# A change to a kernel

A Trainium2 kernel in raw Bass. Each change is traced through the code before it is run; then its result is given, and at the end why.

## The inputs

From the reference program:

~~~python
D_MODEL = 1024
BATCH = 1
SEQ = 512
DEPTH = 2
N_A_LAYERS = DEPTH // 2
N_B_LAYERS = DEPTH - N_A_LAYERS
EPS = 1e-6
A_HEADS = 8
A_DK = 128
A_DV = 256
A_QK_W = A_HEADS * A_DK
A_V_W = A_HEADS * A_DV
A_CONV_CH = 2 * A_QK_W + A_V_W
A_IN_W = A_CONV_CH + A_V_W + 2 * A_HEADS
CONV_W = 4
CHUNK = 64
B_Q_HEADS = 32
B_KV_HEADS = 4
B_GROUP = B_Q_HEADS // B_KV_HEADS
B_HD = 64
B_W = B_Q_HEADS * B_HD
B_KV_W = B_KV_HEADS * B_HD
WINDOW = 128
BLOCK = 128
N_BUCKETS = 32
MAX_DIST = 128
DEPTH_2 = 1
N_META = 16
D_MIX = D_MODEL
M_HEADS = 4
M_HEAD_DIM = (D_MIX // 2) // M_HEADS
M_WIDTH = M_HEADS * M_HEAD_DIM
F_HEADS = 8
F_HEAD_DIM = (D_MIX - M_WIDTH) // F_HEADS
F_WIDTH = F_HEADS * F_HEAD_DIM
Q_BLOCK = 128
PROJ_SIZES = (M_WIDTH, M_WIDTH, M_WIDTH, M_WIDTH, M_HEADS, M_HEADS, F_WIDTH, F_WIDTH, F_WIDTH, F_HEADS)
PROJ_DIM = 4 * M_WIDTH + 2 * M_HEADS + 3 * F_WIDTH + F_HEADS
PEER_HEADS = 8
N_KEYS = 128
N_EXPERTS = N_KEYS * N_KEYS
PEER_TOPK = 16
PEER_QDIM = 256
def setup_inputs(seed=0):
    out = dict(first_inputs(seed))
    for name, value in second_inputs(seed + 1).items():
        if name != "x":
            out[name + "_2"] = value
    return out
def setup_inputs(seed=0):
    import zlib
    import numpy as np
    out = dict(_drawn_inputs(seed))
    spreads = {}
    factors = {'a_norm': 2.738,
     'a_o_gain': 4.501,
     'kv_norm': 8.0,
     'k_gain': 8.0,
     'b_norm': 8.0,
     'b_q_gain': 8.0,
     'b_sinks': 64.0,
     'norm_mix_2': 20.936,
     'b_igate_2': 64.0,
     'm_out_norm_2': 64.0,
     'f_q_norm_2': 51.681,
     'f_k_norm_2': 55.971,
     'norm_ffn_2': 64.0,
     'conv_qk_2': 5.828,
     'peer_u_2': 2.865}
    for name, (base, spread) in spreads.items():
        noise = np.random.default_rng([zlib.crc32(name.encode()), seed]).standard_normal(out[name].shape)
        drawn = base * np.exp(spread * noise) if base else spread * noise
        out[name] = __import__('jax').numpy.asarray(drawn.astype(out[name].dtype))
    for name, factor in factors.items():
        out[name] = (out[name] * factor).astype(out[name].dtype)
    return out
~~~

## The kernel

This version passes the check below. Parts that the changes do not touch are left out, as marked.

~~~python
from contextlib import ExitStack, contextmanager, nullcontext
import numpy as np
import concourse.bass as bass
from concourse import mybir
F32 = mybir.dt.float32
U32 = mybir.dt.uint32
F32R = mybir.dt.float32r
ACT = mybir.ActivationFunctionType
ALU = mybir.AluOpType
AX = mybir.AxisListType
P = 128
D = 1024
KD = D // P
T = 512
# ... lines 15 to 17 left out
HA, DK, DV = 8, 128, 256
QKV_TILES = (2 * HA * DK + HA * DV) // P
HB, KVB, HD = 32, 4, 64
# ... lines 21 to 23 left out
HF, DF = 8, 64
# ... lines 25 to 28 left out
C_ONES, C_HALVES, C_LE, C_LEVEL = 0, 128, 256, 384
# ... lines 30 to 40 left out
V_FQK = 42
# ... lines 42 to 69 left out
class Chain:
    def __init__(self, eng, sem, base=0):
        self.eng, self.sem, self.base, self.n = eng, sem, base, 0
# ... lines 73 to 76 left out
class Marks:
    def __init__(self, eng, sem):
        self.eng, self.sem, self.n = eng, sem, 0
# ... lines 80 to 85 left out
class Core:
    def __init__(self, nc, stack):
        self.nc, self.stack = nc, stack
    shared = None
    def keep(self, name, shape, dt=F32):
        return self.stack.enter_context(self.nc.sbuf_tensor(name, shape, dt))
# ... lines 92 to 97 left out
    def stage(self):
        return ExitStack() if self.shared is None else nullcontext(self.shared[0])
    def open_block(self, ctx):
        return ctx.enter_context(self.nc.Block()) if self.shared is None else self.shared[1]
def sb(nc, ctx, name, shape, dt=F32, side=None):
    return ctx.enter_context(nc.sbuf_tensor(name, shape, dt, side=side))
def sb_parts(nc, ctx, name, shape, side=None):
# ... lines 105 to 113 left out
def stage_load(nc, core, a):
    loaded = nc.alloc_semaphore("loaded")
# ... lines 116 to 128 left out
        def _(dve):
            nc.vector.memset(core.eps[:, 0:1], EPS)
            nc.vector.memset(core.eps[:, 1:2], 64 * EPS)
def stage_norm(nc, core, tag, tiles, gain, h_t, natural=None, whole=None):
    sem = lambda n: nc.alloc_semaphore(f"{tag}_{n}")
    squared, meaned, rooted, scaled, turned, stored, hi_ready, split, own_squared = map(sem, (
# ... lines 135 to 143 left out
        ps = banks(nc, ctx, f"{tag}_ps", 4)
        block = core.open_block(ctx)
# ... lines 146 to 176 left out
        def _(pool):
            for i, (x, rows, _c) in enumerate(tiles):
                pool.wait_ge(meaned, i + 1)
                nc.gpsimd.tensor_tensor(ss[0:rows, 2, i:i + 1], ss[0:rows, 1, i:i + 1],
                                        core.c[0:rows, C_MHALF:C_MHALF + 1], ALU.pow).then_inc(rooted, 1)
# ... lines 182 to 229 left out
class Weights:
    def __init__(self, w, kt, n0=None, chunks=None, groups=None):
        self.view, self.n0, self.groups, self.parts = w_view(w, kt), n0, groups, kt // 4
        self.k, self.n = (KD, 256) if groups is None else (4, 512)
        self.chunks = chunks if groups is None else len(groups) * self.parts
    def source(self, c):
        if self.groups is None:
            return self.view[:, :, bass.ds(self.n0 + 256 * c, 256)]
        group, part = divmod(c, self.parts)
# ... lines 239 to 241 left out
class Ring:
    def __init__(self, nc, core, plan):
        self.raw, self.raw_at = [], []
        for b in range(2):
            self.raw.append(core.keep(f"weights_raw{b}", [P, 2048]))
            self.raw_at.append(nc.sbuf_base - 2048 * 4)
        self.loaded = [nc.alloc_semaphore(f"weights_loaded{b}") for b in range(2)]
        self.plan, self.at, self.filled = plan, -1, 0
# ... lines 250 to 259 left out
class Split:
    POOL = 512
    def __init__(self, nc, core, ctx, tag, shared_opening=False):
        self.nc, self.ring, self.w = nc, core.ring, core.ring.take()
        self.base = self.ring.filled
        self.after = self.ring.plan[self.ring.at + 1] if self.ring.at + 1 < len(self.ring.plan) else None
        self.hi, self.lo = ([sb(nc, ctx, f"{tag}_w_{part}{b}", [P, 2048], F32R) for b in range(2)] for part in ("hi", "lo"))
        self.hi_ready, self.ready = nc.alloc_semaphore(f"{tag}_w_hi"), nc.alloc_semaphore(f"{tag}_w_split")
        self.opened, self.opened_hi = (nc.alloc_semaphore(f"{tag}_w_opened"), nc.alloc_semaphore(f"{tag}_w_opened_hi")) if shared_opening else (None, None)
# ... lines 269 to 343 left out
        ps = banks(nc, ctx, f"{tag}_ps", 4)
        block = core.open_block(ctx)
        @block.sync
        def _(sp):
            split.loads(sp)
        @block.gpsimd
        def _(pool):
            split.split_lo(pool)
        @block.tensor
        def _(pe):
            products_t(nc, pe, split, h_t, spans, ps, done, free)
        @block.vector
        def _(dve):
            split.open_vector(dve)
            split.split_hi(dve, 0, 1)
            if pairs > 1:
                with dve.Fori(1, pairs) as i:
                    for b in range(2):
                        dve.wait_ge(done, i * 4 * ns + (b - 1) * 2 * ns)
                        split.split_hi(dve, i, b)
# ... lines 364 to 374 left out
def stage_proj_conv(nc, core, tag, h_t, taps, out, spans, width, shared_opening=True):
    done, free, conved, step, zeroed, activated = (
        nc.alloc_semaphore(f"{tag}_{n}") for n in ("product", "bank_free", "conved", "conv_step", "zeroed", "activated"))
# ... lines 378 to 383 left out
        ps = banks(nc, ctx, f"{tag}_ps", 4)
        block = core.open_block(ctx)
        @block.sync
        def _(sp):
            split.loads(sp)
        @block.gpsimd
        def _(pool):
            split.split_lo(pool)
        @block.tensor
        def _(pe):
            products_t(nc, pe, split, h_t, spans, ps, done, free)
# ... lines 395 to 439 left out
class UnitRows:
    def __init__(self, nc, core, ctx, qk):
        self.nc, self.core, self.qk = nc, core, qk
        self.inverse = sb(nc, ctx, "ur_inverse", [HA, 2, T], side="right")
        self.squared, self.summed, self.rooted, self.inverted, self.cast, self.scaled = (
            nc.alloc_semaphore(f"ur_{n}") for n in ("squared", "summed", "rooted", "inverted", "cast", "scaled"))
    def sums(self, sq):
        nc, core = self.nc, self.core
# ... lines 448 to 451 left out
            def _(act):
                for n in range(2 * HA):
                    if n >= 2:
                        act.wait_ge(self.summed, n - 1)
                    nc.scalar.activation(sq[:, n % 2, :], self.qk[:, n, :], ACT.Square).then_inc(self.squared, 1)
                for kind in range(2):
                    act.wait_ge(self.summed, HA * (kind + 1))
                    nc.scalar.activation(self.inverse[:, kind, :], ps[kind][0:HA, :], ACT.Sqrt, bias=core.eps[0:HA, 0:1]).then_inc(self.rooted, 1)
            @block.tensor
            def _(pe):
                for n in range(2 * HA):
                    kind, h = divmod(n, HA)
                    pe.wait_ge(self.squared, n + 1)
                    nc.tensor.matmul(ps[kind][0:HA, :], core.e[:, C_COLUMN + h * HA:C_COLUMN + (h + 1) * HA], sq[:, n % 2, :],
                                     start=(h == 0), stop=(h == HA - 1)).then_inc(self.summed, 1)
            @block.vector
            def _(dve):
                for kind in range(2):
                    dve.wait_ge(self.rooted, kind + 1)
                    nc.vector.reciprocal(self.inverse[:, kind, :], self.inverse[:, kind, :]).then_inc(self.inverted, 1)
    def scale(self):
        nc, core = self.nc, self.core
# ... lines 474 to 486 left out
            def _(dve):
                for n in range(2 * HA):
                    dve.wait_ge(self.cast, n + 1)
                    nc.vector.scalar_tensor_tensor(self.qk[:, n, :], self.qk[:, n, :], DK ** -0.5 if n < HA else 1.0, ps[n % 4][:, :],
                                                   ALU.mult, ALU.mult).then_inc(self.scaled, 1)
# ... lines 492 to 496 left out
def stage_delta_gates(nc, core, h_t, w, rows, cols):
    sem = lambda n: nc.alloc_semaphore(f"dg_{n}")
# ... lines 499 to 506 left out
        ps = banks(nc, ctx, "dg_ps", 2)
        block = core.open_block(ctx)
# ... lines 509 to 512 left out
        def _(sp):
            sp.wait_ge(zeroed, 1)
            sp.dma_start(wg[:, :, 0:8], wv[:, :, ab:ab + 8]).then_inc(loaded, 16)
            sp.dma_start(wg[:, :, 32:40], wv[:, :, ab + 8:ab + 16]).then_inc(loaded, 16)
# ... lines 517 to 567 left out
def stage_delta_chunks(nc, core, qk_in, v, rows, cols, ss):
    sem = lambda n: nc.alloc_semaphore(f"dc_{n}")
# ... lines 570 to 577 left out
    k_t = lambda h: qk_in[:, HA + h, :]
# ... lines 579 to 582 left out
    with core.stage() as ctx:
# ... lines 584 to 586 left out
        tb, tbg, kn, kd, wt, qd, qk, eg = (two(n) for n in ("tb", "tbg", "kn", "kd", "wt", "qd", "qk", "eg"))
        vn, vnew, st, junk = two("vn", TT * DV), two("vnew", DV), two("st", DV), two("junk", DV)
        ba, bb, bc, bd = (banks(nc, ctx, f"dc_p{n}", 2) for n in "abcd")
        block = core.open_block(ctx)
# ... lines 591 to 795 left out
    core = Core(nc, stack)
    core.c = core.keep("consts", [P, C_KEPT])
    core.v = core.keep("v128_sb", [P, V_WIDTH])
    core.x = core.keep("x_sb", [P, TT, D])
    core.eps = core.keep("eps_sb", [P, 2])
    core.ring = Ring(nc, core, weights_plan(a))
    return core
def open_early(nc, core, ctx):
    core.e = sb(nc, ctx, "early_consts", [P, C_EARLY])
    core.r = sb(nc, ctx, "c32_sb", [32, R_KEPT])
    core.ta = sb(nc, ctx, "taps_a_sb", [P, QKV_TILES, 4])
    core.tm = sb(nc, ctx, "taps_m_sb", [P, 2 * HM, 4])
def products_n(nc, pe, w, split, h_t, tiles, ps, c, free, done, spent, finished=None, h_ready=None):
    group, part = divmod(c, w.parts)
# ... lines 810 to 828 left out
def wait_spent(eng, w, c, nt, done, spent):
    group, part = divmod(c, w.parts)
# ... lines 831 to 840 left out
def stage_proj_n(nc, core, tag, h_t, tiles, engine, emit, whole=None):
    product, taken, spent, h_hi, h_split = (nc.alloc_semaphore(f"{tag}_{n}") for n in ("product", "taken", "spent", "h_hi", "h_split"))
# ... lines 843 to 848 left out
        ps = banks(nc, ctx, f"{tag}_ps", 8)
        block = core.open_block(ctx)
        @block.sync
        def _(sp):
            split.loads(sp)
        @block.gpsimd
        def _(pool):
            split.split_lo(pool)
        @block.tensor
        def _(pe):
            def free(u):
                if u >= 8:
                    pe.wait_ge(taken, u - 7)
            split.wait_opened(pe)
            for c in range(w.chunks):
                products_n(nc, pe, w, split, h_t, tiles, ps, c, free, product, spent, h_ready=None if whole is None else h_split)
# ... lines 865 to 876 left out
        def _(act):
            if whole is None:
                split.open_scalar(act)
            if engine == "scalar":
                take(act)
            else:
                split_hi(act)
        @block.vector
        def _(dve):
            if whole is not None:
                split_whole(nc, dve, whole, h_t, w.parts, h_hi, h_split)
            else:
                split.open_vector(dve)
            if engine == "scalar":
                split_hi(dve)
            else:
                take(dve)
X_COLS = [(P, i * P) for i in range(TT)]
def add_to_x(nc, core, width=512):
# ... lines 896 to 899 left out
def stage_delta_out(nc, core, whole, o, ss, gain, o_t):
    sem = lambda n: nc.alloc_semaphore(f"do_{n}")
    gain_loaded, spent, h_hi, h_split = map(sem, ("gain_loaded", "spent", "h_hi", "h_split"))
    meaned, rooted, product, gated, normed, mixed, step, turned, taken = map(
# ... lines 904 to 911 left out
        ps, pt = banks(nc, ctx, "do_ps", 6), banks(nc, ctx, "do_pt", 2)
        block = core.open_block(ctx)
# ... lines 914 to 916 left out
        def _(sp):
            sp.dma_start(gb[:, :], gain.partition_broadcast(P)).then_inc(gain_loaded, 16)
            split.loads(sp)
# ... lines 920 to 939 left out
        def _(pool):
            pool.wait_ge(meaned, 1)
            nc.gpsimd.tensor_tensor(rstd[:, 1, :], rstd[:, 0, :], core.c[:, C_MHALF:C_MHALF + 1].to_broadcast([P, TT * HA]),
                                    ALU.pow).then_inc(rooted, 1)
            split.split_lo(pool)
# ... lines 945 to 982 left out
def stage_shared_k(nc, core, kv, k_t):
    sem = lambda n: nc.alloc_semaphore(f"sk_{n}")
    squared, step, meaned, rooted, normed, turned, taken, gained = map(
        sem, ("squared", "step", "meaned", "rooted", "normed", "turned", "taken", "gained"))
    KW = KVB * HD
    with core.stage() as ctx:
        sq = sb(nc, ctx, "sk_sq", [P, TT, KW])
# ... lines 990 to 992 left out
        ps = banks(nc, ctx, "sk_ps", 4)
        block = core.open_block(ctx)
        @block.scalar
        def _(act):
            nc.scalar.activation(sq[:, :, :], kv[:, :, 0:KW], ACT.Square).then_inc(squared, 1)
        @block.gpsimd
        def _(pool):
            pool.wait_ge(meaned, 1)
            nc.gpsimd.tensor_tensor(r[:, 2, :], r[:, 1, :], core.c[:, C_MHALF:C_MHALF + 1].to_broadcast([P, TT * KVB]),
                                    ALU.pow).then_inc(rooted, 1)
        @block.tensor
        def _(pe):
            pe.wait_ge(normed, TT)
            for h in range(KVB):
                for i in range(TT):
                    last = nc.tensor.transpose(ps[h][:, i * P:(i + 1) * P], kn[:, i, h, :, :].rearrange("p a d -> p (a d)"),
                                               core.c[:, C_IDENT:C_IDENT + P])
                last.then_inc(turned, 1)
        @block.vector
        def _(dve):
            nc.vector.tensor_tensor(g[:, :], core.v[:, V_QGK:V_QGK + 1], core.v[:, V_QGK + 1:V_QGK + 2], ALU.mult).then_inc(gained, 1)
            dve.wait_ge(squared, 1)
            nc.vector.tensor_reduce(r[:, 0, :], sq[:, :, :].rearrange("p i (h d) -> p (i h) d", d=HD), AX.X, ALU.add).then_inc(step, 1)
            dve.wait_ge(step, 1)
            nc.vector.tensor_scalar(r[:, 1, :], r[:, 0, :], 1.0 / HD, EPS, ALU.mult, ALU.add).then_inc(meaned, 1)
            dve.wait_ge(rooted, 1)
# ... lines 1019 to 1022 left out
            dve.wait_ge(gained, 1)
            for h in range(KVB):
                dve.wait_ge(turned, h + 1)
                nc.vector.tensor_scalar(k_t[:, h, :], ps[h][:, :], g[:, 0:1], None, ALU.mult).then_inc(taken, 1)
def stage_head_scale(nc, core, tag, q_t, tiles, cols, out, bank=None):
    sem = lambda n: nc.alloc_semaphore(f"{tag}_{n}")
    squared, summed, rooted, inverted = map(sem, ("squared", "summed", "rooted", "inverted"))
    w = len(cols) * 2 * tiles
    with core.stage() as ctx:
        sq = sb(nc, ctx, f"{tag}_sq", [P, 2, T])
        rt = sb(nc, ctx, f"{tag}_rt", [P, w])
        ps = banks(nc, ctx, f"{tag}_ps", 1)[0] if bank is None else bank
        block = core.open_block(ctx)
        @block.scalar
        def _(act):
            for n in range(tiles):
                if n >= 2:
                    act.wait_ge(summed, n - 1)
                nc.scalar.activation(sq[:, n % 2, :], q_t[:, n, :], ACT.Square).then_inc(squared, 1)
            act.wait_ge(summed, tiles)
            nc.scalar.activation(rt[:, :], ps[:, 0:w], ACT.Sqrt, bias=core.eps[:, 1:2]).then_inc(rooted, 1)
        @block.tensor
        def _(pe):
            for n in range(tiles):
                pe.wait_ge(squared, n + 1)
                for i, c in enumerate(cols):
                    at = (i * tiles + n) * 2
                    last = nc.tensor.matmul(ps[:, at:at + 2], sq[:, n % 2, c:c + P], core.e[:, C_PAIR:C_PAIR + 2], start=True, stop=True)
                last.then_inc(summed, 1)
        @block.vector
        def _(dve):
            dve.wait_ge(rooted, 1)
            nc.vector.reciprocal(out.rearrange("p i h -> p (i h)"), rt[:, :]).then_inc(inverted, 1)
    return inverted
class Bias:
    def __init__(self, nc, core):
        self.nc, self.core = nc, core
        self.loaded, self.product, self.masked, self.stored, self.back, self.flipped, self.copied = (
            nc.alloc_semaphore(f"rb_{n}") for n in ("loaded", "product", "masked", "stored", "back", "flipped", "copied"))
    def rows(self, tables, rel_bias, scratch, room):
        nc, core = self.nc, self.core
# ... lines 1064 to 1068 left out
            def _(sp):
                sp.dma_start(rb[:, :], rel_bias).then_inc(self.loaded, 16)
                sp.dma_start(buckets[:, :], tables[:, R_KEPT:R_WIDTH]).then_inc(self.loaded, 16)
                sp.wait_ge(self.masked, 1)
                sp.dma_start(scratch, row[:, :]).then_inc(self.stored, 16)
            @block.tensor
            def _(pe):
                pe.wait_ge(self.loaded, 32)
                nc.tensor.matmul(ps[0:HB, 0:384], rb[:, :], buckets[:, 0:384], start=True, stop=True).then_inc(self.product, 1)
            @block.vector
            def _(dve):
                dve.wait_ge(self.product, 1)
                nc.vector.tensor_tensor(row[:, :], ps[0:HB, 0:384], buckets[:, 384:768], ALU.add).then_inc(self.masked, 1)
    def flip(self, scratch, shifted, bias):
        nc, core = self.nc, self.core
        with core.stage() as ctx:
# ... lines 1085 to 1105 left out
            def _(dve):
                for i in range(HB // 2):
                    dve.wait_ge(self.flipped, i + 1)
                    nc.vector.tensor_copy(bias[:, 2 * i:2 * i + 2, :], turn[i % 4][:, :].rearrange("p (h s) -> p h s", h=2)).then_inc(self.copied, 1)
def stage_window_attention(nc, core, q_t, k_t, kv, rq, bias, sinks, z):
    sem = lambda n: nc.alloc_semaphore(f"wa_{n}")
    (loaded, scored, biased, step, shifted, expd, sunk, turned, act_taken, dve_taken, mixed, weighted, gated) = map(sem, (
# ... lines 1113 to 1116 left out
    with core.stage() as ctx:
# ... lines 1118 to 1123 left out
        tp = banks(nc, ctx, "wa_tp", 2)
        po = banks(nc, ctx, "wa_po", 2)
        block = core.open_block(ctx)
# ... lines 1127 to 1129 left out
        def _(sp):
            sp.dma_start(snk[:, :], sinks.partition_broadcast(P)).then_inc(loaded, 16)
# ... lines 1132 to 1177 left out
        def _(act):
            def exp(u):
                s0 = first(U[u][0])
                act.wait_ge(shifted, u + 1)
                for e in range(4):
                    last = nc.scalar.activation(lg[:, u % 2, e, s0:256], lg[:, u % 2, e, s0:256], ACT.Exp,
                                                bias=col(u, 2, slice(e, e + 1)), accum_out=col(u, 4, slice(e, e + 1)))
# ... lines 1185 to 1203 left out
        def _(dve):
# ... lines 1205 to 1228 left out
            def take(u):
# ... lines 1230 to 1233 left out
                nc.vector.tensor_copy(pt[:, u % 2, 2:4, b0:2, :], tp[1][:, :].rearrange("p (e b t) -> p e b t", e=2, b=2)[:, :, b0:2, :]).then_inc(dve_taken, 1)
# ... lines 1235 to 1256 left out
        def _(pool):
            for u, (n, g) in enumerate(U):
                pool.wait_ge(weighted, u + 1)
                zz = z[:, n, g * 256:(g + 1) * 256]
                nc.gpsimd.tensor_tensor(zz, zz, tmp[:, u % 2, :], ALU.mult).then_inc(gated, 1)
def stage_turn(nc, core, tag, src, n, out):
    turned, taken = [nc.alloc_semaphore(f"{tag}_turned{i}") for i in range(2)], [nc.alloc_semaphore(f"{tag}_taken{i}") for i in range(2)]
    with core.stage() as ctx:
        ps = banks(nc, ctx, f"{tag}_ps", 4)
        block = core.open_block(ctx)
        @block.tensor
        def _(pe):
            for k in range(n):
                if k >= 4:
                    pe.wait_ge(taken[k % 2], k // 2 - 1)
                for i in range(TT):
                    last = nc.tensor.transpose(ps[k % 4][:, i * P:(i + 1) * P], src[:, i, k * P:(k + 1) * P], core.c[:, C_IDENT:C_IDENT + P])
                last.then_inc(turned[k % 2], 1)
        @block.scalar
        def _(act):
            for k in range(0, n, 2):
                act.wait_ge(turned[0], k // 2 + 1)
                nc.scalar.activation(out[:, k, :], ps[k % 4][:, :], ACT.Copy).then_inc(taken[0], 1)
        @block.vector
        def _(dve):
            for k in range(1, n, 2):
                dve.wait_ge(turned[1], k // 2 + 1)
                nc.vector.tensor_copy(out[:, k, :], ps[k % 4][:, :]).then_inc(taken[1], 1)
def delta_block(nc, core, a):
    with ExitStack() as ctx:
        qk = sb(nc, ctx, "qk_t", [P, 2 * HA, T])
# ... lines 1288 to 1309 left out
def window_block(nc, core, a, scratch):
    silu_to = lambda dst: (lambda c, i, product: nc.scalar.activation(dst[:, i, c * 512:(c + 1) * 512], product, ACT.Silu))
    with ExitStack() as ctx:
        q_t = sb(nc, ctx, "q_t", [P, HB * HD // P, T])
        with ExitStack() as c2:
            z = sb(nc, c2, "z", [P, TT, HB * HD])
            kv = sb(nc, c2, "kv", [P, TT, 2 * KVB * HD])
            k_t = sb(nc, c2, "k_t", [P, KVB, T])
# ... lines 1318 to 1330 left out
            with ExitStack() as c3:
                bias = sb(nc, c3, "bias", [P, HB, 256])
# ... lines 1333 to 1335 left out
                stage_window_attention(nc, core, q_t, k_t, kv, rq, bias, a["b_sinks"], z)
            stage_turn(nc, core, "tb", z, HB * HD // P, q_t)
        stage_proj_n(nc, core, "ob", None, X_COLS, "vector", add_to_x(nc, core), whole=q_t)
S_TILES = [(META, 0, 0)] + [(P, META + P * i, P * i) for i in range(TT)]
HALF2 = T2 // 2
MQ, MV, MO, MI, MF, FQ, FV, FF = 0, 1024, 1536, 2048, 2052, 2056, 3080, 3592
def stage_mix_gates(nc, core, h_t, w, mrow, acol, emcol, negc):
    sem = lambda n: nc.alloc_semaphore(f"mg_{n}")
    zeroed, loaded, product, vstep, astep, turned, cast, cast_taken, split = map(
        sem, ("zeroed", "loaded", "product", "vector_step", "scalar_step", "turned", "cast", "cast_taken", "weights_split"))
    G = GATE_COLS
    with core.stage() as ctx:
# ... lines 1348 to 1353 left out
        ps = banks(nc, ctx, "mg_ps", 2)
        pt = banks(nc, ctx, "mg_pt", 1)[0]
        pc = banks(nc, ctx, "mg_pc", 4)
        block = core.open_block(ctx)
        wv = w_view(w, KD)
        @block.sync
        def _(sp):
            sp.wait_ge(zeroed, 1)
            for dst, src, n in ((0, MI, HM), (32, MF, HM), (64, FF, HF)):
                with nc.allow_non_contiguous_dma("a few gate columns"):
                    sp.dma_start(wg[:, :, dst:dst + n], wv[:, :, src:src + n]).then_inc(loaded, 16)
        @block.tensor
        def _(pe):
            pe.wait_ge(split, 2)
            for half in range(2):
                for k in range(KD):
                    cols = slice(half * HALF2, (half + 1) * HALF2)
                    last = matmul_parts(nc, ps[half][0:G, 0:HALF2], (wp[0][:, k, :], wp[1][:, k, :]),
# ... lines 1372 to 1381 left out
            for u in range(2 * HF):
# ... lines 1383 to 1385 left out
                nc.tensor.matmul(pc[u % 4][:, 0:HALF2], core.r[0:HF, R_SEL + h * P:R_SEL + (h + 1) * P],
                                 nc8[:, half * HALF2:(half + 1) * HALF2], start=True, stop=True).then_inc(cast, 1)
        @block.scalar
        def _(act):
            act.wait_ge(vstep, 3)
            nc.scalar.activation(t[1][:, :], t[1][:, :], ACT.Exp, scale=-1.0).then_inc(astep, 1)
            act.wait_ge(astep, 1)
            nc.scalar.activation(t[1][:, :], t[1][:, :], ACT.Ln, bias=1.0).then_inc(astep, 1)
            act.wait_ge(vstep, 10)
            nc.scalar.activation(am[:, 1, :], am[:, 1, :], ACT.Exp, scale=-1.0).then_inc(astep, 1)
            for u in range(2 * HF):
                h, half = divmod(u, 2)
                act.wait_ge(cast, u + 1)
                nc.scalar.activation(negc[:, h, half * HALF2:(half + 1) * HALF2], pc[u % 4][:, 0:HALF2], ACT.Copy).then_inc(cast_taken, 1)
        @block.vector
        def _(dve):
# ... lines 1402 to 1406 left out
            for half in range(2):
                then(nc.vector.tensor_scalar(t[0][:, half * HALF2:(half + 1) * HALF2], ps[half][0:G, 0:HALF2], core.v[0:G, V_BI:V_BI + 1], None, ALU.add))
# ... lines 1409 to 1421 left out
def stage_mlstm(nc, core, qk, v, mrow, acol, nd):
    sem = lambda n: nc.alloc_semaphore(f"ml_{n}")
    cast, shifted, expd, masked, scored, weighted, mixed, taken = map(
# ... lines 1425 to 1429 left out
    N = len(S_TILES)
    with core.stage() as ctx:
# ... lines 1432 to 1434 left out
        po = banks(nc, ctx, "ml_po", 2)
        block = core.open_block(ctx)
        e = lambda h, j, a=0, n=None: ew[0:S_TILES[j][0], h % 2, offs[j] + a:offs[j] + (T - S_TILES[j][2] if n is None else a + n)]
        @block.tensor
        def _(pe):
            for h in range(HM):
                if h >= 2:
                    pe.wait_ge(shifted, N * (h - 1))
                nc.tensor.matmul(pm[h % 2][:, :], core.r[0:HM, R_SEL + h * P:R_SEL + (h + 1) * P], mrow[:, META:], start=True, stop=True).then_inc(cast, 1)
                for j, (rows, c, t0) in enumerate(S_TILES):
                    u = h * N + j
                    if u >= 4:
                        pe.wait_ge(weighted, u - 3)
                    nc.tensor.matmul(psc[u % 4][0:rows, 0:T - t0], qk[:, HM + h, c:c + rows], qk[:, h, META + t0:T2], start=True, stop=True).then_inc(scored, 1)
                for i in range(TT):
# ... lines 1450 to 1452 left out
                    pe.wait_ge(weighted, h * N + i + 2)
                    for j in range(i + 2):
                        rows, c, t0 = S_TILES[j]
                        last = nc.tensor.matmul(po[u % 2][:, 0:DM + 1], e(h, j, i * P - t0, P), v[0:rows, j, h, :], start=(j == 0), stop=(j == i + 1))
                    last.then_inc(mixed, 1)
        @block.vector
        def _(dve):
            for h in range(HM):
# ... lines 1461 to 1465 left out
                for j, (rows, c, t0) in enumerate(S_TILES):
                    u = h * N + j
# ... lines 1468 to 1473 left out
        def _(act):
            for h in range(HM):
                for j in range(N):
                    act.wait_ge(shifted, h * N + j + 1)
                    nc.scalar.activation(e(h, j), e(h, j), ACT.Exp, scale=-1.0).then_inc(expd, 1)
                for i in range(TT):
                    u = h * TT + i
                    act.wait_ge(mixed, u + 1)
                    nc.scalar.activation(nd[:, i, h, :], po[u % 2][:, 0:DM + 1], ACT.Copy).then_inc(taken, 1)
        @block.gpsimd
        def _(pool):
            for h in range(HM):
                for j in range(1, N):
                    pool.wait_ge(expd, h * N + j + 1)
                    nc.gpsimd.tensor_tensor(e(h, j, 0, P), e(h, j, 0, P), core.e[:, C_LE:C_LE + P], ALU.mult).then_inc(masked, 1)
class MlstmOut:
    STEPS = 9
    def __init__(self, nc, core, ctx, nd, emcol, so, gain, y):
        sem = lambda n: nc.alloc_semaphore(f"mo_{n}")
        self.nc, self.core, self.nd, self.emcol, self.so, self.gain = nc, core, nd, emcol, so, gain
        self.loaded, self.step, self.divided, self.squared, self.meaned, self.rooted = map(sem, ("loaded", "step", "divided", "squared", "meaned", "rooted"))
        self.gb = sb(nc, ctx, "mo_gain", [P, HM * DM])
        self.r = sb(nc, ctx, "mo_r", [P, 6, TT * HM])
        self.sq = sb(nc, ctx, "mo_sq", [P, TT, HM * DM])
# ... lines 1498 to 1501 left out
    def square(self, act):
        act.wait_ge(self.divided, 1)
        self.nc.scalar.activation(self.sq[:, :, :], self.ym, ACT.Square).then_inc(self.squared, 1)
    def root(self, pool):
        pool.wait_ge(self.meaned, 1)
        self.nc.gpsimd.tensor_tensor(self.r[:, 5, :], self.r[:, 4, :], self.core.c[:, C_MHALF:C_MHALF + 1].to_broadcast([P, TT * HM]),
                                     ALU.pow).then_inc(self.rooted, 1)
    def advance(self, dve, k):
# ... lines 1510 to 1518 left out
        elif k == 2:
            dve.wait_ge(self.step, 2)
            nc.vector.reciprocal(r[:, 2, :], r[:, 1, :]).then_inc(self.step, 1)
# ... lines 1522 to 1524 left out
        elif k == 4:
            dve.wait_ge(self.squared, 1)
            nc.vector.tensor_reduce(r[:, 3, :], self.sq[:, :, :].rearrange("p i (h d) -> p (i h) d", h=HM), AX.X, ALU.add).then_inc(self.step, 1)
# ... lines 1528 to 1530 left out
        elif k == 6:
            dve.wait_ge(self.rooted, 1)
            nc.vector.tensor_tensor(yh, yh, wide(5), ALU.mult).then_inc(self.step, 1)
        elif k == 7:
            dve.wait_ge(self.step, 5)
            dve.wait_ge(self.loaded, 16)
            nc.vector.tensor_tensor(ym, ym, self.gb[:, :].unsqueeze(1).to_broadcast([P, TT, HM * DM]), ALU.mult).then_inc(self.step, 1)
# ... lines 1538 to 1587 stand in the diff
        "scored", "biased", "step", "shifted", "expd", "turned_a", "turned_b", "scalar_taken", "vector_taken", "mixed", "weighted"))
    ident = core.c[:, C_IDENT:C_IDENT + P]
    U = [(h, i) for h in range(HF) for i in range(TT)]
    nb = lambda u: sum(1 for w in range(u + 1) if U[w][1] >= 2)
    with core.stage() as ctx:
        lg = sb(nc, ctx, "fa_lg", [P, 2, T2])
        pt = sb(nc, ctx, "fa_pt", [P, 2, 5, P])
        sm = sb(nc, ctx, "fa_sm", [P, 3, 4])
        sc = [banks(nc, ctx, f"fa_sc{e}", 2) for e in range(2)]
        tp = banks(nc, ctx, "fa_tp", 2)
# ... lines 1598 to 1604 stand in the diff
        @block.sync
        def _(sp):
            out.load(sp)
        @block.gpsimd
        def _(pool):
            out.root(pool)
        @block.tensor
        def _(pe):
# ... lines 1613 to 1619 stand in the diff
                for p in range(2):
                    last = nc.tensor.matmul(sc[p][u % 2][:, 0:hw], qk[half, h // 2, META + i * P:META + (i + 1) * P],
                                            qk[half, 4 + h // 2, p * hw:(p + 1) * hw], start=True, stop=True)
                last.then_inc(scored, 1)
            def turn(u):
# ... lines 1625 to 1628 left out
                for j in range(min(3, i + 2)):
                    rows, c, _t = S_TILES[j]
                    last = nc.tensor.transpose(tp[0][0:rows, j * P:(j + 1) * P], lg[:, u % 2, c:c + rows], ident)
                last.then_inc(turned_a, 1)
                if i >= 2:
                    if nb(u) > 1:
                        pe.wait_ge(dve_taken, nb(u) - 1)
                    for j in range(3, i + 2):
                        rows, c, _t = S_TILES[j]
                        last = nc.tensor.transpose(tp[1][:, (j - 3) * P:(j - 2) * P], lg[:, u % 2, c:c + rows], ident)
                    last.then_inc(turned_b, 1)
            def mix(u):
# ... lines 1641 to 1643 left out
                pe.wait_ge(act_taken, u + 1)
                if i >= 2:
                    pe.wait_ge(dve_taken, nb(u))
                for j in range(i + 2):
# ... lines 1648 to 1653 stand in the diff
                nc.tensor.matmul(po[n % 2][:, :], ident, core.e[:, C_LEVEL:C_LEVEL + 512], start=True, stop=True)
            turn(0)
            for u in range(len(U)):
                if u + 3 < len(U):
                    scores(u + 3)
                if u + 1 < len(U):
# ... lines 1660 to 1662 left out
        def _(act):
            def exp(u):
                i = U[u][1]
                act.wait_ge(shifted, u + 1)
                nc.scalar.activation(lg[:, u % 2, 0:width(i)], lg[:, u % 2, 0:width(i)], ACT.Exp, bias=col(u, 1), accum_out=col(u, 2)).then_inc(expd, 1)
            def take(u):
                act.wait_ge(turned_a, u + 1)
                if u >= 2:
                    act.wait_ge(mixed, u - 1)
# ... lines 1672 to 1677 stand in the diff
            for u in range(len(U)):
                if u + 2 < len(U):
# ... lines 1680 to 1686 stand in the diff
            own = Marks(dve, step)
            def logits(u):
                h, i = U[u]
                hw = width(i) // 2
# ... lines 1691 to 1709 left out
            def take(u):
                i = U[u][1]
                if i >= 2:
                    dve.wait_ge(turned_b, nb(u))
# ... lines 1714 to 1719 stand in the diff
            take(0)
            for u, (h, i) in enumerate(U):
                if u + 2 < len(U):
                    logits(u + 2)
                    shift(u + 2, top(u + 2, causal(u + 2)))
                dve.wait_ge(expd, u + 1)
                inverse = own.mark(nc.vector.reciprocal(col(u, 3), col(u, 2)))
                if u + 1 < len(U):
                    take(u + 1)
                own.after(inverse)
                dve.wait_ge(mixed, u + 1)
# ... lines 1731 to 1736 stand in the diff
    with ExitStack() as outer:
        xm, core.one = sb(nc, outer, "meta_sb", [META, D]), sb(nc, outer, "one_sb", [P, T2])
        tiles = [(xm[:, :], META, 0)] + [(core.x[:, i, :], P, META + i * P) for i in range(TT)]
        y = sb(nc, outer, "y", [P, TT, D])
        with ExitStack() as ctx:
# ... lines 1742 to 1744 left out
            vf = sb(nc, ctx, "vf", [P, 5, HF * DF])
# ... lines 1746 to 1751 left out
            with ExitStack() as c3:
# ... lines 1753 to 1755 left out
                    def _(sp):
                        sp.dma_start(xm[:, :], a["meta"]).then_inc(meta_loaded, 16)
                        sp.wait_ge(meta_loaded, 16)
                    @block.vector
                    def _(dve):
                        nc.vector.memset(vm[:, :, :, DM:DM + 1], 1.0)
                        nc.vector.memset(core.one[:, :], 1.0)
                stage_norm(nc, core, "n2", tiles, V_NORM2, h)
                stage_proj_conv(nc, core, "pm", h, core.tm, mqk, [(0, HALF2), (HALF2, HALF2)], T2)
                stage_proj_t(nc, core, "pf", h, fqk, [(0, HALF2), (HALF2, HALF2)])
# ... lines 1766 to 1771 left out
                stage_proj_n(nc, core, "po", h, [(P, META + i * P) for i in range(TT)], "scalar",
# ... lines 1773 to 1793 left out
class Query:
    STEPS = 2 * PH
    def __init__(self, nc, core, ctx, h, scores, keys, q):
        self.nc, self.ring, self.w, self.h, self.scores = nc, core.ring, core.ring.take(), h, scores
        self.base = self.ring.filled
        self.keys_loaded, self.product, self.copied, self.scored, self.kept = (
            nc.alloc_semaphore(f"qu_{n}") for n in ("keys_loaded", "product", "copied", "scored", "kept"))
        self.keys, self.q = keys, q
        self.qp, self.sp = banks(nc, ctx, "qu_qp", 2), banks(nc, ctx, "qu_sp", 2)
    def tiles(self, n):
        return range(1) if n < PH else range(1, TT)
    def loads(self, sp, keys):
        sp.dma_start(self.keys, keys).then_inc(self.keys_loaded, 16)
# ... lines 1807 to 1821 left out
    def dots(self, pe, n):
# ... lines 1823 to 1826 left out
        for m, tile in enumerate(self.tiles(n)):
            if n or m == 2:
                pe.wait_ge(self.kept, self.kepts(n, m))
            for j in range(2):
                last = nc.tensor.matmul(self.sp[m % 2][:, j * P + m // 2 * 2 * P:(j + 1) * P + m // 2 * 2 * P], self.q[:, j, m * P:(m + 1) * P],
                                        self.keys[:, 2 * (n % PH) + j, :], start=True, stop=True)
# ... lines 1833 to 1851 left out
class TopK:
    PIECES = 4
    HEADS = PH // PIECES
    def __init__(self, nc, core, ctx, scores, ids, gate, chosen):
        self.nc, self.core, self.scores, self.ids, self.gate, self.chosen = nc, core, scores, ids, gate, chosen
        self.step, self.shifted, self.expd, self.ids_ready, self.gated = (
            nc.alloc_semaphore(f"tk_{n}") for n in ("step", "shifted", "expd", "ids_ready", "gated"))
# ... lines 1859 to 1866 left out
        self.tp = sb(nc, ctx, "tk_tp", [P, n, TOPK], U32)
# ... lines 1868 to 1893 left out
    def choose(self, tile, p):
# ... lines 1895 to 1901 left out
        self.top16(n, self.cd, self.ts, self.tp)
        flat = self.tp[:, :, :].rearrange("p h k -> p (h k)")
# ... lines 1904 to 1916 left out
    def gates(self, dve, tile):
# ... lines 1918 to 1920 left out
        then(nc.vector.reciprocal(self.den[:, 1, :], self.den[:, 0, :]))
# ... lines 1922 to 1940 left out
HALF_PIECES = 2 * TopK.PIECES
def stage_experts(nc, core, dense, xn, h, gain, keys, ids, gate, chosen, dot, u_emb, v_emb, out):
    sem = lambda n: nc.alloc_semaphore(f"ex_{n}")
# ... lines 1944 to 1946 left out
    gained, dotted, gelud, weighed, spread, mixed, seeded, closed, copied, stored, gloaded, passed = map(sem, (
        "gained", "dotted", "gelud", "weighed", "spread", "mixed", "seeded", "closed", "copied", "stored", "gain_loaded", "wait_passed"))
    vector_mixed, weighted, act_step, hotted, scaled, built, evacuated, blocked, finished = map(sem, (
# ... lines 1950 to 1953 left out
    with core.stage() as ctx:
# ... lines 1955 to 1976 left out
        block = core.open_block(ctx)
# ... lines 1978 to 2046 left out
        def _(dve):
# ... lines 2048 to 2057 left out
            def half_piece(n):
                tile, part = n // HALF_PIECES + 1, n % HALF_PIECES
                if part % 2 == 0:
                    dve.wait_ge(query.kept, query.count(PH + (part // 2 + 1) * TopK.HEADS))
# ... lines 2062 to 2094 left out
            last.then_inc(gained, 1)
            dve.wait_ge(gained, 1)
# ... lines 2097 to 2130 left out
        def _(act):
# ... lines 2132 to 2136 left out
            def spread_slot(s):
# ... lines 2138 to 2144 left out
                nc.scalar.activation(diag[:, at, :], ident, ACT.Copy, scale=small[:, 1, at:at + 1]).then_inc(spread, 1)
# ... lines 2146 to 2159 left out
            def scale_hots(k, m):
# ... lines 2161 to 2164 left out
                last.then_inc(scaled, 1)
# ... lines 2166 to 2215 left out
        def _(pe):
# ... lines 2217 to 2239 left out
            def build_batch(k, m):
                g, at = BATCHES * k + m, first_built(k) + 1 + m
                pe.wait_ge(scaled, g + 1)
# ... lines 2243 to 2295 left out
        core = open_core(nc, stack, a)
# ... lines 2297 to 2299 left out
        for part in (lambda: delta_block(nc, core, a), lambda: window_block(nc, core, a, scratch), lambda: mixers(nc, core, a), lambda: peer(nc, core, a, out)):
# ... lines 2301 to 2343 left out
~~~

## The check

Each version is built for the chip and then run in the instruction-level simulator with its race detector on. The run must end, and the outputs must be finite and agree with the reference within bounds. A version can fail by a data race, a semaphore race, a deadlock, NaN or inf, wrong values, a read of memory that it has not written, or a refusal by the build. The simulator fills memory that was never written with NaN and refuses most reads of bytes that still belong to an earlier tile.

## Change 1, to the kernel above

~~~diff
--- before.py
+++ after.py
@@ -1538,50 +1538,48 @@
         else:
             dve.wait_ge(self.step, 6)
             nc.vector.tensor_tensor(ym, ym, self.so[:, :, :], ALU.mult)
-def stage_key_scale(nc, core, k_t, ps):
-    sem = lambda n: nc.alloc_semaphore(f"ks_{n}")
-    gained, squared, summed, rooted, inverted, scaled = map(sem, ("gained", "squared", "summed", "rooted", "inverted", "scaled"))
-    B = len(ps)
-    with core.stage() as ctx:
-        g = sb(nc, ctx, "ks_g", [P, 1])
-        sq = sb(nc, ctx, "ks_sq", [P, 4, HALF2])
-        rt = sb(nc, ctx, "ks_rt", [P, 4, HALF2])
-        block = core.open_block(ctx)
-        part = lambda u: k_t[:, u // 2, u % 2 * HALF2:(u % 2 + 1) * HALF2]
-        N = 8
-        @block.scalar
-        def _(act):
-            def root(u):
-                act.wait_ge(summed, u + 1)
-                if u >= 4:
-                    act.wait_ge(scaled, u - 3)
-                nc.scalar.activation(rt[:, u % 4, :], ps[u % B][:, 0:HALF2], ACT.Sqrt, bias=core.eps[:, 0:1], scale=1.0 / DF).then_inc(rooted, 1)
-            for u in range(N):
-                if u >= 4:
-                    act.wait_ge(summed, u - 3)
-                nc.scalar.activation(sq[:, u % 4, :], part(u), ACT.Square).then_inc(squared, 1)
-                if u:
-                    root(u - 1)
-            root(N - 1)
-        @block.tensor
-        def _(pe):
-            for u in range(N):
-                pe.wait_ge(squared, u + 1)
-                if u >= B:
-                    pe.wait_ge(rooted, u - B + 1)
-                nc.tensor.matmul(ps[u % B][:, 0:HALF2], core.e[:, C_HALVES:C_HALVES + P], sq[:, u % 4, :], start=True, stop=True).then_inc(summed, 1)
-        @block.vector
-        def _(dve):
-            nc.vector.tensor_tensor(g[:, :], core.v[:, V_FQK:V_FQK + 1], core.v[:, V_FQK + 1:V_FQK + 2], ALU.mult).then_inc(gained, 1)
-            dve.wait_ge(gained, 1)
-            for u in range(N):
-                dve.wait_ge(rooted, u + 1)
-                nc.vector.reciprocal(rt[:, u % 4, :], rt[:, u % 4, :]).then_inc(inverted, 1)
-                dve.wait_ge(inverted, u + 1)
-                nc.vector.scalar_tensor_tensor(part(u), part(u), g[:, 0:1], rt[:, u % 4, :], ALU.mult, ALU.mult).then_inc(scaled, 1)
-    return scaled
+class KeyScale:
+    N = 8
+    def __init__(self, nc, core, ctx, k_t, ps):
+        sem = lambda n: nc.alloc_semaphore(f"ks_{n}")
+        self.nc, self.core, self.ps = nc, core, ps
+        self.gained, self.squared, self.summed, self.rooted, self.inverted, self.scaled = map(sem, ("gained", "squared", "summed", "rooted", "inverted", "scaled"))
+        self.g = sb(nc, ctx, "ks_g", [P, 1])
+        self.sq = sb(nc, ctx, "ks_sq", [P, 4, HALF2])
+        self.rt = sb(nc, ctx, "ks_rt", [P, self.N, HALF2])
+        self.part = lambda u: k_t[:, u // 2, u % 2 * HALF2:(u % 2 + 1) * HALF2]
+    def roots(self, act):
+        nc, B = self.nc, len(self.ps)
+        def root(u):
+            act.wait_ge(self.summed, u + 1)
+            nc.scalar.activation(self.rt[:, u, :], self.ps[u % B][:, 0:HALF2], ACT.Sqrt, bias=self.core.eps[:, 0:1], scale=1.0 / DF).then_inc(self.rooted, 1)
+        for u in range(self.N):
+            if u >= 4:
+                act.wait_ge(self.summed, u - 3)
+            nc.scalar.activation(self.sq[:, u % 4, :], self.part(u), ACT.Square).then_inc(self.squared, 1)
+            if u:
+                root(u - 1)
+        root(self.N - 1)
+    def sums(self, pe):
+        nc, B = self.nc, len(self.ps)
+        for u in range(self.N):
+            pe.wait_ge(self.squared, u + 1)
+            if u >= B:
+                pe.wait_ge(self.rooted, u - B + 1)
+            nc.tensor.matmul(self.ps[u % B][:, 0:HALF2], self.core.e[:, C_HALVES:C_HALVES + P], self.sq[:, u % 4, :], start=True, stop=True).then_inc(self.summed, 1)
+    def gains(self, dve):
+        v = self.core.v
+        self.nc.vector.tensor_tensor(self.g[:, :], v[:, V_FQK:V_FQK + 1], v[:, V_FQK + 1:V_FQK + 2], ALU.mult).then_inc(self.gained, 1)
+        dve.wait_ge(self.gained, 1)
+    def scale(self, dve, u):
+        nc = self.nc
+        dve.wait_ge(self.rooted, u + 1)
+        nc.vector.reciprocal(self.rt[:, u, :], self.rt[:, u, :]).then_inc(self.inverted, 1)
+        dve.wait_ge(self.inverted, u + 1)
+        nc.vector.scalar_tensor_tensor(self.part(u), self.part(u), self.g[:, 0:1], self.rt[:, u, :], ALU.mult, ALU.mult).then_inc(self.scaled, 1)
 WARM = 8
-OUT_FROM, OUT_EVERY = 3, 3
+OUT_FROM, OUT_EVERY = 5, 3
+KEYS_AT = {1: 2, 3: 3, 8: 4, 10: 5, 16: 6, 18: 7}
 def stage_forgetting_attention(nc, core, qk, v, rq, negc, y, beside):
     sem = lambda n: nc.alloc_semaphore(f"fa_{n}")
     (scored, biased, step, shifted, expd, turned_a, turned_b, act_taken, dve_taken, mixed, weighted) = map(sem, (
@@ -1598,7 +1596,7 @@
         po = banks(nc, ctx, "fa_po", 2)
         out = MlstmOut(nc, core, ctx, *beside)
         inverted = stage_head_scale(nc, core, "hf", qk[:, 0:4, META:], 4, [i * P for i in range(TT)], rq[:, :, :], tp[0])
-        keyed = stage_key_scale(nc, core, qk[:, 4:8, :], [po[0], po[1], tp[1]])
+        keys = KeyScale(nc, core, ctx, qk[:, 4:8, :], [po[0], po[1], tp[1]])
         block = core.open_block(ctx)
         width = lambda i: META + P * (i + 1)
         col = lambda u, k: sm[:, u % 3, k:k + 1]
@@ -1613,7 +1611,7 @@
             def scores(u):
                 h, i = U[u]
                 if i == 0 and h % 2 == 0:
-                    pe.wait_ge(keyed, h + 2)
+                    pe.wait_ge(keys.scaled, h + 2)
                 half, hw = slice(64 * (h % 2), 64 * (h % 2) + 64), width(i) // 2
                 if u >= 2:
                     pe.wait_ge(biased, u - 1)
@@ -1648,6 +1646,7 @@
                     rows, c, _t = S_TILES[j]
                     last = nc.tensor.matmul(po[u % 2][:, 0:DF], pt[0:rows, u % 2, j, :], v[0:rows, j, h * DF:(h + 1) * DF], start=(j == 0), stop=(j == i + 1))
                 last.then_inc(mixed, 1)
+            keys.sums(pe)
             for u in range(3):
                 scores(u)
             for n in range(WARM):
@@ -1672,6 +1671,7 @@
                 n = min(2, U[u][1] + 1)
                 nc.scalar.activation(pt[0:META, u % 2, 0, :], tp[0][0:META, 0:P], ACT.Copy)
                 nc.scalar.activation(pt[:, u % 2, 1:1 + n, :], tp[0][:, P:P + n * P].rearrange("p (j t) -> p j t", t=P), ACT.Copy).then_inc(act_taken, 1)
+            keys.roots(act)
             exp(0)
             exp(1)
             take(0)
@@ -1680,7 +1680,7 @@
                     exp(u + 2)
                 if u + 1 < len(U):
                     take(u + 1)
-                if u == OUT_FROM + 3 * OUT_EVERY:
+                if u == OUT_FROM + 3 * OUT_EVERY + 1:
                     out.square(act)
         @block.vector
         def _(dve):
@@ -1714,6 +1714,9 @@
                     dve.wait_ge(mixed, u - 1)
                     nc.vector.tensor_copy(pt[:, u % 2, 3:i + 2, :], tp[1][:, 0:(i - 1) * P].rearrange("p (j t) -> p j t", t=P)).then_inc(dve_taken, 1)
             dve.wait_ge(inverted, 1)
+            keys.gains(dve)
+            for u in range(2):
+                keys.scale(dve, u)
             for u in range(2):
                 logits(u)
                 shift(u, top(u, causal(u)))
@@ -1731,6 +1734,8 @@
                 stage, at = divmod(u - OUT_FROM, OUT_EVERY)
                 if at == 0 and 0 <= stage < MlstmOut.STEPS:
                     out.advance(dve, stage)
+                if u in KEYS_AT:
+                    keys.scale(dve, KEYS_AT[u])
                 nc.vector.tensor_scalar(y[:, i, HM * DM + h * DF:HM * DM + (h + 1) * DF], po[u % 2][:, 0:DF], col(u, 3), None, ALU.mult).then_inc(weighted, 1)
 def mixers(nc, core, a):
     meta_loaded = nc.alloc_semaphore("meta_loaded")
~~~

### Trace

**1. Diff, hunk by hunk.**
- `stage_key_scale` becomes `KeyScale`. It has the same semaphores; `ks_rt` grows from 4 to 8 slots of HALF2 and `ks_sq` stays at 4. The waits of `root` on `scaled` disappear. The work splits into `roots` (ACT), `sums` (PE), `gains` and `scale(u)` (DVE).
- `OUT_FROM` goes from 3 to 5, and `KEYS_AT = {1: 2, 3: 3, 8: 4, 10: 5, 16: 6, 18: 7}` is new.
- The constructor receives banks `[po[0], po[1], tp[1]]`, so B = 3.
- `scores` waits on `keys.scaled` instead of `keyed`.
- PE calls `keys.sums(pe)` before `scores(0..2)` and the WARM matmuls.
- ACT calls `keys.roots(act)` before `exp(0)`.
- `out.square` moves to u == `OUT_FROM + 3 * OUT_EVERY + 1` = 15.
- DVE runs `gains`, `scale(0)` and `scale(1)` before the first `logits`. The other six parts follow `KEYS_AT`.

**2. Slots of `rt` and `sq`.** Does dropping `act.wait_ge(scaled, u - 3)` expose `rt`? `rt[:, u, :]` has 8 slots for N = 8, so each is written once by ACT and then inverted in place by DVE after `rooted` u+1. No slot is reused. `sq` slot 0 is rewritten at u = 4 after `wait_ge(self.summed, 1)`, the increment of the matmul that read it. At u = 7 the wait is summed 4, the reader of slot 3. Both close.

**3. In-place scaling of the keys.** DVE writes `part(u)` after `rooted` u+1. ACT's root(u) waits `summed` u+1, which needs `squared` u+1, so the Square that read `part(u)` has completed. The reciprocal and the following read are separated by `dve.wait_ge(self.inverted, u + 1)`, and `g` by `gained`. The Trainium skill page on VectorE says the DRAIN does not make a same-engine read-after-write safe; these waits supply the order.

**4. Do the scores find scaled keys?** Part u covers tile u//2. Scores of head h read tile h//2.
- h = 0: wait 2, parts 0 and 1, scaled before `logits(0)`.
- h = 2, u = 8: wait 4. PE issues `scores(8)` at loop trip 5. DVE scales parts 2 and 3 at trips 1 and 3.
- h = 4, u = 16: wait 6. PE trip 13; DVE trips 8 and 10.
- h = 6, u = 24: wait 8. PE trip 21; DVE trips 16 and 18.

An odd head reuses its even neighbour's tile. DVE writes tiles that no scores issued so far have read, so there is no conflict.

**5. Can that cycle?** DVE trip 3 needs `mixed` 4, from PE trip 3, and `logits(5)`, whose scores PE issues at trip 2. Neither needs `scores(8)`. DVE trip 18 needs `mixed` 19 and scores(20), issued at PE trip 17, before trip 21. At the start, `sums` needs only ACT, `roots` needs only PE, and `scale(0)` and `scale(1)` need rooted 1 and 2. No cycle follows.

**6. MlstmOut.** `advance` stages 0..8 fall at u = 5, 8, 11, 14, 17, 20, 23, 26, 29, all below 32. Stage 4 waits `squared` at u = 17, and ACT issues the square at 15. The square waits `divided`, whose increment stands in left-out lines. If it comes by stage 3, it is issued at DVE trip 14, which needs `mixed` 15. PE mix(14) needs act_taken 15, and ACT issues take(14) at its trip 13. That closes.

**7. Banks inside `sums`.** Bank use is u = 0, 3, 6 on po[0]; 1, 4, 7 on po[1]; 2, 5 on tp[1]. Before u = 3 the wait is rooted 1, and before u = 7 it is rooted 5, so root(4), the previous reader of po[1], has finished. Reuse within `sums` is guarded. At its exit PE has observed rooted 5 at most: root(5), root(6) and root(7) may still be reading.

**8. First writes to those banks after `sums`.** Is `po` free when the warm matmuls arrive? The PE sequence is `keys.sums(pe)`, `scores(0)`, `scores(1)`, `scores(2)`, then `for n in range(WARM):` with `nc.tensor.matmul(po[n % 2][:, :], ident, ...)`. The loop body holds no wait. Its first write hits po[0], last read by root(6), which must see rooted 7. Its second hits po[1], last read by root(7), which must see rooted 8.

Waits PE passes on the way:
- `scores(0)`: `pe.wait_ge(keys.scaled, 2)`. The second increment follows only rooted 2.
- `scores(1)`: none, as u < 2 and i = 1.
- `scores(2)`: `pe.wait_ge(biased, 1)`. That increment belongs to `logits(0)` on DVE, after `inverted` and `keys.scale(dve, 1)`, so the highest `rooted` that DVE awaited is 2.

`inverted` comes from the head scale, whose sqrt on ACT is issued ahead of `keys.roots`; it carries nothing about later roots.

**9. What ordered it before the change?** DVE ran all eight part scalings, each with `dve.wait_ge(rooted, u + 1)` up to 8, before `logits(0)`. Hence `biased` 1 implied rooted 8, and the warm writes were ordered behind the last roots. The move to `KEYS_AT` delays the waits for rooted 3..8 to DVE trips 1..18, each of which lies beyond `mixed` 2 or later, thus after the warm matmuls.

**10. Could the left-out lines close it?** The rest of `logits` is left out. For unit 0 it consumes scores, and nothing printed gives it a wait on ACT's last roots. The first ACT result after `roots` is `exp(0)`, which waits `shifted` 1; PE needs it only at `turn(0)`, after the warm loop. PE's queue order does not cover ACT's reads. By likely timing root(7) may finish while `logits(0)` runs, but that is not an order. The Trainium skill's PSUM page says a TensorE write and a ScalarE read on one bank and quadrant at once collide, and asks for a semaphore guard per bank.

**11. Other banks.** tp[1]'s last root is 5. Its next writer is the turn of unit 2, whose `lg` went through ACT's exp, behind `roots`, so rooted 8 is implied there. After `sums`, `tp[0]` is first written by `turn(0)`, also behind exp(0). The scores write `sc`, which `ks` never used. Only po[0] and po[1] in the warm loop remain open.

**12. Space.** `ks_rt` adds 4 × 264 × 4 = 4224 bytes per partition (with T2 = 528). The total cannot be formed from the printed lines.

**13. Weighing.** Deadlock, key readiness and slot reuse close. The open item is ACT's root(6) and root(7) reading po[0] and po[1] against PE's warm writes, with PE's knowledge of `rooted` stopping at 5. A detector that asks for an order should report this on the first pass through the stage. The reservation is that the body of `logits` is partly unseen and the real timing probably separates the accesses. The forecast is a data race on the `po` banks.

Verdict before the run: it fails with a data race (chance of passing: 20 in 100).

### Result

The version failed with a data race.

~~~text
PsumBankConflict: PSUM bank conflict (core 0): PE WRITE(fa_po0) and the earlier Activation READ(fa_po0) both use PSUM bank 6, partitions 0-31, and nothing orders them: the earlier instruction is Activation instruction #789 and engine PE is only synchronized with Activation instructions through #788.
Prior Instruction I-11849 : ACT Activation wait:S[ks_summed]>=7 out=[dt.float32@ks_rt_set+1584:[[2112, 128], [1, 264]]] in=[dt.float32@fa_po0_set:[[512, 128], [1, 264]], dt.float32@eps_sb_set:[[2, 128], [1, 1]], 0.015625, 0] func=ActivationFunctionType.Sqrt  update:S[ks_rooted]++1
Current Instruction I-11344 :  PE Matmult out=[dt.float32@fa_po0_set:[[512, 128], [1, 512]]] in=[dt.float32@early_consts_set+384:[[1602, 128], [1, 512]], dt.float32@consts_set:[[257, 128], [1, 128]]] start_tensor_calc=True stop_tensor_calc=True tile_size=(128, 128) tile_position=(0, 0) 
~~~

## Trying a fix

Step 8 found it. Matmult I-11344 is the first warm write of `po[0]`; Activation I-11849 (instruction #789, `summed` 7, `rt` offset 1584 = 6 × 264) is root(6). Through #788 fits Square(7), via `squared` 8. The repair is PE waiting for all eight roots, covering `po[1]` too.

~~~diff
--- before.py
+++ after.py
@@ -1650,4 +1650,5 @@
             for u in range(3):
                 scores(u)
+            pe.wait_ge(keys.rooted, keys.N)
             for n in range(WARM):
                 nc.tensor.matmul(po[n % 2][:, :], ident, core.e[:, C_LEVEL:C_LEVEL + 512], start=True, stop=True)
~~~

`rooted` reaches 8 only when root(7) has completed, and ACT runs root(6) before it, so both warm banks are free. The roots need only `summed` 8, which PE issued in `sums`, so the wait closes no cycle. It adds no space. What remains is a fault that the first one hid, in the spread scaling or in the shifted `MlstmOut` stages, whose left-out lines cannot be checked; their printed waits close. Chance of passing: 90 in 100.

The patched version passed the check.

The run confirms that the added wait ends the conflict and the check found no second fault behind it; the patched version was not run on a chip. The patch cures the fault. It orders one pair more than the banks need: the first warm matmul writes `po[0]`, for which `rooted` 7 is enough, yet it now waits for root(7) on `po[1]` as well. The spreading of the scalings over `KEYS_AT` is kept. The printed lines show no other place to mend.

## Why change 1 failed

Within one Block, a bank and quadrant that ACT reads may be written by PE only after a wait that covers the last read. The wait in `keys.sums(pe)` that reaches furthest into ACT's queue is `squared` 8, and root(6) and root(7) are both issued after that Square. Neither `scaled` 2 nor `biased` 1 reaches further. Before the change, DVE's early wait for `rooted` 8 was carried to PE by `biased` 1.

A chip is exposed too: the Trainium skill's PSUM page says a TensorE write and a ScalarE read in one bank and quadrant collide, and the matmul could also overwrite sums not yet read. Whether timing separates them was not run.

The trace in hindsight. Step 8 decided it, with step 9 explaining what had protected the banks. Step 7 is false in "root(5), root(6) and root(7) may still be reading": PE also waits `squared` 8, and that Square is issued after root(5), so PE is ordered behind root(5). Step 13 repeats this in "PE's knowledge of `rooted` stopping at 5"; the effective value is 6. Steps 6, 10 and 11 rested partly on left-out lines; in step 11 the wait of the turns on ACT's exp is not printed. The result settles the doubt of step 10: no unseen line orders root(6) before the warm write. Root(7) on `po[1]` has no message of its own. The patched version orders both.

To carry over. When work is spread out so that a consumer no longer waits for all of a producer's results early, check each bank or buffer that the producer reads: its next writer, here a warm-up matmul without a wait, may have relied on the old early wait.
